# A change to a kernel

A Trainium2 kernel in raw Bass. Each change is traced through the code before it is run; then its result is given, and at the end why.

## The inputs

From the reference program:

~~~python
D_MODEL = 2048
BATCH = 1
SEQ = 256
DEPTH = 1
DEC_BATCH = 8
DEC_SEQ = 1
PAST_LEN = 2048
PAGE_SIZE = 128
N_QK_HEADS = 16
N_V_HEADS = 32
HEAD_K = 128
HEAD_V = 128
KEY_DIM = N_QK_HEADS * HEAD_K
VAL_DIM = N_V_HEADS * HEAD_V
QKV_DIM = 2 * KEY_DIM + VAL_DIM
QKV_CONV = 4
CHUNK = 64
SC_DIM = D_MODEL
SC_CONV = 3
D_FF = ((8 * D_MODEL // 3 + 255) // 256) * 256
PLE_DIM = 256
EPS = 1e-6
IN_SIZES = (KEY_DIM, KEY_DIM, VAL_DIM, VAL_DIM, N_V_HEADS, N_V_HEADS,
            SC_DIM, SC_DIM, SC_DIM, D_MODEL, D_MODEL)
IN_DIM = sum(IN_SIZES)
IN_SPLITS = tuple(int(s) for s in np.cumsum(IN_SIZES)[:-1])
kernel_name = "hybrid_gdn_shortconv_decode_step"
_drawn_inputs = setup_inputs
def setup_inputs(seed: int = 0) -> dict:
    key = jax.random.key(seed)
    ks = jax.random.split(key, 32)
    f32 = jnp.float32
    def nrm(k, shape, scale):
        return jax.random.normal(k, shape, f32) * scale
    def gain(k, shape):
        return 1.0 + 0.02 * jax.random.normal(k, shape, f32)
    return {
        "x_prompt": nrm(ks[0], (BATCH, SEQ, D_MODEL), 1.0),
        "x_sample": nrm(ks[1], (DEC_BATCH, DEC_SEQ, D_MODEL), 1.0),
        "state_gdn": nrm(ks[2], (DEPTH, DEC_BATCH, N_V_HEADS, HEAD_K, HEAD_V), 0.05),
        "state_qkv_conv": nrm(ks[3], (DEPTH, DEC_BATCH, QKV_CONV - 1, QKV_DIM), 1.0),
        "state_short_conv": nrm(ks[4], (DEPTH, DEC_BATCH, SC_CONV - 1, SC_DIM), 1.0),
        "p_prompt": nrm(ks[5], (DEPTH, BATCH, SEQ, PLE_DIM), 1.0),
        "p_sample": nrm(ks[6], (DEPTH, DEC_BATCH, DEC_SEQ, PLE_DIM), 1.0),
        "attn_norm": gain(ks[7], (DEPTH, D_MODEL)),
        "w_in": nrm(ks[8], (DEPTH, D_MODEL, IN_DIM), D_MODEL ** -0.5),
        "qkv_conv_w": nrm(ks[9], (DEPTH, QKV_CONV, QKV_DIM), QKV_CONV ** -0.5),
        "a_log": jnp.log(jax.random.uniform(ks[10], (DEPTH, N_V_HEADS), f32, 1.0, 16.0)),
        "dt_bias": nrm(ks[11], (DEPTH, N_V_HEADS), 0.1),
        "gdn_norm": gain(ks[12], (DEPTH, HEAD_V)),
        "w_gdn_out": nrm(ks[13], (DEPTH, VAL_DIM, D_MODEL), VAL_DIM ** -0.5),
        "sconv_w": nrm(ks[14], (DEPTH, SC_CONV, SC_DIM), SC_CONV ** -0.5),
        "w_sconv_out": nrm(ks[15], (DEPTH, SC_DIM, D_MODEL), SC_DIM ** -0.5),
        "w_o": nrm(ks[16], (DEPTH, D_MODEL, D_MODEL), D_MODEL ** -0.5),
        "ffn_norm": gain(ks[17], (DEPTH, D_MODEL)),
        "w_ffn_gate": nrm(ks[18], (DEPTH, D_MODEL, D_FF), D_MODEL ** -0.5),
        "w_ffn_up": nrm(ks[19], (DEPTH, D_MODEL, D_FF), D_MODEL ** -0.5),
        "w_ffn_down": nrm(ks[20], (DEPTH, D_FF, D_MODEL), D_FF ** -0.5),
        "ple_norm": gain(ks[21], (DEPTH, D_MODEL)),
        "w_ple_gate": nrm(ks[22], (DEPTH, D_MODEL, D_MODEL), D_MODEL ** -0.5),
        "w_ple_proj": nrm(ks[23], (DEPTH, PLE_DIM, D_MODEL), PLE_DIM ** -0.5),
        "final_norm": gain(ks[24], (D_MODEL,)),
    }
def setup_inputs(seed=0):
    import zlib
    import numpy as np
    out = dict(_drawn_inputs(seed))
    spreads = {}
    factors = {'gdn_norm': 8.0, 'ffn_norm': 4.616, 'ple_norm': 8.0, 'final_norm': 2.832}
    for name, (base, spread) in spreads.items():
        noise = np.random.default_rng([zlib.crc32(name.encode()), seed]).standard_normal(out[name].shape)
        drawn = base * np.exp(spread * noise) if base else spread * noise
        out[name] = __import__('jax').numpy.asarray(drawn.astype(out[name].dtype))
    for name, factor in factors.items():
        out[name] = (out[name] * factor).astype(out[name].dtype)
    return out
~~~

## The kernel

This version passes the check below. Parts that the changes do not touch are left out, as marked.

~~~python
from contextlib import ExitStack
import concourse.bass as bass
from concourse import mybir
F32 = mybir.dt.float32
F32R = mybir.dt.float32r
I8 = mybir.dt.int8
ALU = mybir.AluOpType
ACT = mybir.ActivationFunctionType
ds = bass.ds
P = 128
COLS = 256
KT = 4
# ... lines 13 to 22 left out
        self.sem, self.k = sem, 0
# ... lines 24 to 30 left out
    def __init__(self, rows, col, kts, rhs, tiles=2, kind="", arg=0, kt0=0, xready=None):
        self.rows, self.col, self.kts, self.rhs, self.tiles = rows, col, kts, rhs, tiles
        self.kind, self.arg, self.kt0, self.xready = kind, arg, kt0, xready
class Phase:
    def __init__(self, name, iters, pairs):
        self.name, self.iters, self.pairs = name, iters, pairs
        self.pieces = sum(len(q.kts) for q in pairs)
        assert iters == 1 or (self.pieces % RAW == 0 and len(pairs) % 2 == 0), name
def trunk(nc, I, O):
    D = I["w_in"].shape[1]
    T = I["x_prompt"].shape[1]
    NB = I["x_sample"].shape[0]
    N = T + NB
    DTL = D // P
# ... lines 45 to 52 left out
    PD = I["w_ple_proj"].shape[1]
# ... lines 54 to 58 left out
    NPB = DTL // 2
    QSCALE = float(P) ** -0.5
    BLK = T // P
# ... lines 62 to 83 left out
    ident = new("ident", [P, P])
# ... lines 85 to 110 left out
    S = new("S", [P, 4, P])
# ... lines 112 to 156 left out
    pp = at("pp", [P, DTL, N], F32, regT + 4 * DTL * N)
# ... lines 158 to 164 left out
    ssum = at("ssum", [P, BLK + 1, NPB], F32, regS + 17408 + 2112)
    rs = at("rs", [P, BLK + 1], F32, regS + 17408 + 2112 + 128)
    junk = at("junk", [P, BLK + 1, 2 * COLS], F32, regS + 17408 + 2112 + 256)
    assert regS + 17408 + 2112 + 256 + 8 * COLS * (BLK + 1) <= end
    gain = at("gain", [P, D], F32, regO)
    prow = at("prow", [P, BLK + 1, PD], F32, regS)
    phi = at("phi", [P, PD // P, N], F32R, regS + 4096)
    plo = at("plo", [P, PD // P, N], F32R, regS + 8192)
    yrow = at("yrow", [P, BLK + 1, D], F32, regO + 4 * DTL * N)
# ... lines 174 to 179 left out
    with ctx:
        bank = [ctx.enter_context(nc.psum_tensor(f"bank{i}", [P, 512], F32)) for i in range(8)]
        def sem(name):
            return ctx.enter_context(nc.semaphore(name))
        raw_loaded = [sem(f"raw_loaded{i}") for i in range(RAW)]
        hi_ready, lo_ready, piece_used = sem("hi_ready"), sem("lo_ready"), sem("piece_used")
        pair_free = [sem("pair_free0"), sem("pair_free1")]
        xhi_ready, xlo_ready = sem("xhi_ready"), sem("xlo_ready")
        sq_ready, sum_ready, mean_ready, rstd_ready = sem("sq_ready"), sem("sum_ready"), sem("mean_ready"), sem("rstd_ready")
# ... lines 189 to 220 left out
        fg_scaled, a_hi, a_ready = sem("fg_scaled"), sem("a_hi"), sem("a_ready")
        p_in, p_turned, pg_scaled, pg_done = sem("p_in"), sem("p_turned"), sem("pg_scaled"), sem("pg_done")
        acc_sq, acc_done, gain_in, ssum_set = sem("acc_sq"), sem("acc_done"), sem("gain_in"), sem("ssum_set")
# ... lines 224 to 230 stand in the diff
        wo = I["w_o"].rearrange("o (k p) n -> p (o k) n", p=P)
        wfg = I["w_ffn_gate"].rearrange("o (k p) n -> p (o k) n", p=P)
        wfu = I["w_ffn_up"].rearrange("o (k p) n -> p (o k) n", p=P)
        wfd = I["w_ffn_down"].rearrange("o (k p) n -> p (o k) n", p=P)
        wpg = I["w_ple_gate"].rearrange("o (k p) n -> p (o k) n", p=P)
        wpp = I["w_ple_proj"].rearrange("o (k p) n -> p (o k) n", p=P)
        X = (xhi, xlo)
        KTS = DTL // KT
        K4 = [KT] * KTS
        XR = {n: i * DTL for i, n in enumerate(("attn", "yb", "o0", "o1", "mix", "ffn"))}
        XR["ple_p"] = 6 * DTL
        XR["ple"] = 6 * DTL + PD // P
        def mk(rows, col, rhs, kind, arg=0, kts=K4, tiles=2, kt0=0, xr=None):
            return Pair(rows, col, kts, rhs, tiles, kind, arg, kt0, xr)
        def qkvpair(kind, gx):
            if kind[0] == "v":
                p = int(kind[1])
                return mk(win, lambda it, f=gx: 2 * KEY + f(it) * 512 + p * COLS, X, "qkv", ("v", p, gx), xr="attn")
            b = {"q": 0, "k": KEY}[kind]
            return mk(win, lambda it, f=gx: (f(it) + b // COLS) * COLS, X, "qkv", (kind, 0, gx), xr="attn")
        def zpair(p, gx):
            return mk(win, lambda it: Z0 + gx(it) * 512 + p * COLS, X, "z", (p, gx), xr="attn")
# ... lines 253 to 255 left out
        const = lambda n: (lambda it: n)
        def layer_pairs(gx):
            return [qkvpair(k, gx) for k in ("k", "q", "v0", "v1")] + [zpair(0, gx), spair("sc", SC0, gx), spair("sh", SH0, gx), zpair(1, gx)]
        phases = [
            Phase("first", 1, [mk(win, lambda it: A0, X, "ab", tiles=1, xr="attn")] + layer_pairs(const(0))),
            *[Phase(f"group{n}", 1, layer_pairs(const(n))) for n in range(1, NG)],
            Phase("last_group", 1, [spair("sb", SB0, const(i)) for i in range(6)]),
            Phase("sb", 1, [spair("sb", SB0, const(i)) for i in range(6, NPB)]),
            Phase("gates", NPB, [spair("gate", GA0, cur), spair("gate", GB0, cur)]),
            Phase("yb0", 1, [mk(wsc, lambda it, n=n: n * COLS, X, "yb", const(n), xr="yb") for n in range(4)]),
            Phase("yb1", 2, [mk(wsc, lambda it, n=n: (2 * it + 4 + n) * COLS, X, "yb", (lambda it, n=n: 2 * it + 4 + n), xr="yb") for n in range(2)]),
            Phase("ya0", 4, [mk(wga, lambda it, n=n: (2 * it + n) * COLS, X, "ya", (lambda it, n=n: 2 * it + n), xr="o0") for n in range(2)]),
            Phase("ya1", 4, [mk(wga, lambda it, n=n: (2 * it + n) * COLS, X, "ya", (lambda it, n=n: 2 * it + n), kt0=DTL, xr="o1") for n in range(2)]),
            Phase("wo", 1, [mk(wo, lambda it, n=n: n * COLS, X, "addh", const(n), xr="mix") for n in range(NPB)]),
# ... lines 270 to 273 left out
        assert sum(down) == HALF
        for half in range(2):
            for part, lo_, n_ in (("r", 0, FP - NB), ("s", FP - NB, NB)):
# ... lines 277 to 279 left out
                phases.append(Phase(name, n_ // 2 if part == "s" else 1, sum([[
                    mk(wfg, lambda it, gx=gx, r=r: (gx(it) + r) * COLS, X, "fg", (ax, half, r), xr="ffn"),
                    mk(wfu, lambda it, gx=gx, r=r: (gx(it) + r) * COLS, X, "fu", (ax, half, r), xr="ffn")]
# ... lines 283 to 290 stand in the diff
            pc += ph.pieces * ph.iters
            qc += len(ph.pairs) * ph.iters
        PIECES = pc
        by = {ph.name: ph for ph in phases}
        def mul(it, n, c):
            return it * n + c
        def walk(eng, work):
            for ph in phases:
# ... lines 299 to 305 left out
        def steps(table, ph, it, j):
            b = j - KTS if ph.name == "first" else j
            out = []
            for which, gr in (("prev", prev_of(ph, it)), ("cur", cur_of(ph, it))):
                if gr is not None:
# ... lines 311 to 315 left out
        MAKES = {"gates": "yb0", "yb1": "ya0", "ya0": "ya1", "ya1": "wo", "wo": "ffn0r", "down1": "pgate"}
        XKEY = {"yb0": "yb", "ya0": "o0", "ya1": "o1", "wo": "mix", "ffn0r": "ffn", "pgate": "ple"}
        GAIN = {"ffn0r": 320, "pgate": 336}
        XSRC = {"yb0": lambda kt: yb[:, kt, :], "ya0": lambda kt: o_all[:, kt, :], "ya1": lambda kt: o_all[:, DTL + kt, :],
                "wo": lambda kt: sgB[:, kt, :], "ffn0r": lambda kt: h[:, kt, :], "pgate": lambda kt: h[:, kt, :]}
        def makes(ph, it, j):
            i = j - (ph.pieces - 3)
# ... lines 323 to 328 stand in the diff
        def freed_all(eng, ph):
            n = ph.q0 + ph.iters * len(ph.pairs) - 1
# ... lines 331 to 342 left out
                    "prev": {0: ("r",), 2: ("e1",), 4: ("u1",), 6: ("s2", "olo"), 9: ("o",)},
                    "first": {6: ("exponents",), 7: ("lt",)}}
# ... lines 345 to 352 stand in the diff
            sp.dma_start(arow[:, :], I["attn_norm"][0].rearrange("(t p) -> t p", p=P)).then_inc(x_in[0], 16)
            for q in range(4):
# ... lines 355 to 358 left out
            def body(ph, it):
                j = 0
                for q in ph.pairs:
                    kt = q.kt0
                    for n in q.kts:
                        p = ph.p0 + j
                        if p >= RAW:
                            sp.wait_ge(lo_ready, mul(it, ph.pieces, p - RAW + 1))
                        sp.dma_start(raw[:, p % RAW, 0:n, :], q.rows[:, kt:kt + n, ds(q.col(it), COLS)]).then_inc(raw_loaded[p % RAW], 16)
                        kt += n
                        j += 1
            for ph in phases:
# ... lines 371 to 373 left out
            for q in range(4):
                c = slice(512 * q, 512 * q + 512)
                for b in (1, 0):
                    sp.wait_ge(y_out[b], q + 1)
                    sp.dma_start(yo[0, b * P:(b + 1) * P, c], yrow[:, b, c]).then_inc(out_stored, 16)
                if q == 1:
                    sp.wait_ge(y_out[BLK], 1)
                    sp.dma_start(O["y_sample"][:, 0, :], yrow[0:NB, BLK, :]).then_inc(out_stored, 16)
# ... lines 382 to 391 left out
        def _(pool):
# ... lines 393 to 429 left out
            def finish(grp):
                pool.wait_ge(sct_staged, grp + 1)
                pool.sem_inc(pool_passed, 1)
                pool.dma_start(O["sc_p"][0, 0, :, ds(grp * COLS, COLS)], stg2[0:2, :, :].rearrange("p a b -> p (a b)")[:, 0:COLS]).then_inc(sct_stored, 16)
                pool.dma_start(O["sc_s"][0, :, 1, ds(grp * COLS, COLS)], stg2[2:10, :, :].rearrange("p a b -> p (a b)")[:, 0:COLS]).then_inc(sct_stored, 16)
# ... lines 435 to 498 left out
            pool.wait_ge(piece_used, 8)
# ... lines 500 to 541 left out
            def squares_in(n):
                for i in range(1, NPB):
                    if n == 0 and i in (3, 5):
                        load(0, 0, (i - 3) // 2)
                    pool.wait_ge(acc_sq, NPB * n + i + 1)
                    pool.wait_ge(acc_done, (NPB - 1) * n + i - 1) if n or i > 1 else None
                    pool.tensor_tensor(acc[:, :, :], acc[:, :, :], et[:, 2 * (i % 2):2 * (i % 2) + 2, :], ALU.add).then_inc(acc_done, 1)
            squares_in(0)
            for c in range(2):
# ... lines 551 to 556 left out
                if c == 0:
                    for s in range(2):
                        pool.wait_ge(piece_used, by["down0"].p0 + 20 + 16 * s)
# ... lines 560 to 563 left out
            pool.memset(ssum[:, :, :], 1.0).then_inc(ssum_set, 1)
            squares_in(1)
            pool.dma_start(gain[:, :], I["final_norm"].partition_broadcast(P)).then_inc(gain_in, 16)
        @block.tensor
        def _(pe):
# ... lines 569 to 576 left out
            def acc_sums(n):
                pe.wait_ge(acc_done, (NPB - 1) * n)
                mm(bank[4][:, 0:N], ones[:, :], acc[:, 0, :], True, False)
                mm(bank[4][:, 0:N], ones[:, :], acc[:, 1, :], False, True).then_inc(sum_ready, 1)
            def turn_out(i):
                freed(pe, by["pgate"], 0, i)
                if i > 0:
                    pe.wait_ge(y_gained, i)
                for b in range(BLK + 1):
# ... lines 586 to 592 stand in the diff
                if t == 0:
# ... lines 594 to 600 stand in the diff
                B = bank
                heads = [slice(i * CH, i * CH + CH) for i in range(4)]
                def apply(out, vec_, c):
# ... lines 604 to 606 left out
                if slot == "kk":
# ... lines 608 to 612 left out
                    for n in range(4):
                        t = slice((n // 2) * CH, (n // 2 + 1) * CH)
                        pe.transpose(B[6][:, n * P:(n + 1) * P], sqk[:, 2 + n % 2, t], ident[:, :])
# ... lines 616 to 717 left out
            def extra(ph, it, j):
# ... lines 719 to 733 left out
                if ph.name == "first" and j == 9:
# ... lines 735 to 738 left out
                    for q in (Gc, prep[0:32, 3, :], prep[0:32, 5, :], prep[0:32, 6, :]):
                        for c in range(NCH):
                            src = q[:, c * CH:(c + 1) * CH]
                            pe.transpose(bank[7][:, n * 32:(n + 1) * 32], src, ident[0:32, 0:32])
# ... lines 743 to 760 left out
                elif ph.name == "yb0" and j == 2:
                    pe.wait_ge(d_ready, 1)
                    for i in range(2):
                        m = pe.transpose(bank[5][:, i * P:(i + 1) * P], so[:, 0, :, :].rearrange("p a b -> p (a b)")[:, i * P:(i + 1) * P], ident[:, :])
# ... lines 765 to 774 stand in the diff
            def turn_vec():
                pe.wait_ge(v_in, 16 * 10)
                pe.wait_ge(h_copied, DTL // 2)
                pe.wait_ge(h_copied_odd, DTL // 2)
                for i in range(3):
                    r = 113 if i == 2 else P
                    m = pe.transpose(bank[5][:, i * P:i * P + r], vrow[0:r, i, :], ident[0:r, 0:r])
                m.then_inc(vec_turned, 1)
            def turn_states(batch):
# ... lines 784 to 789 left out
                for n, u in enumerate(range(5 * batch, min(5 * batch + 5, DTL))):
                    m = pe.transpose(b[:, 96 * n:96 * n + 96], st_rows[:, u, :], ident[0:96, 0:96])
                if batch == 3:
                    for u in range(4):
                        m = pe.transpose(b[:, 96 + 64 * u:160 + 64 * u], sc_rows[:, u, :], ident[0:64, 0:64])
                m.then_inc(st_turned, 1)
# ... lines 796 to 806 stand in the diff
                                sl = (ph.p0 + j + i) % SPLIT
                                for k in range(KT):
                                    kt = KT * i + k
                                    out = bank[2 * par + t][:, 0:N]
# ... lines 811 to 814 left out
                                if t == 1:
                                    m.then_inc(piece_used, 1)
                            if t == 0:
                                m.then_inc(half_done, 1)
                                turn_out(NPB - 2)
                        continue
                    kt, last = 0, sum(q.kts) - 1
                    for m_ in q.kts:
                        if q.rhs[0] is ahi:
                            pe.wait_ge(a_ready, FP * int(q.xready[3:]) + (kt + m_ + 1) // 2)
                        else:
                            pe.wait_ge(xlo_ready, XR[q.xready] + kt + m_)
                        pe.wait_ge(lo_ready, piece(ph, it, j))
# ... lines 828 to 834 stand in the diff
                                m = mm(out, w[1], q.rhs[0][:, kt + k, :], False, kt + k == last)
                        m.then_inc(piece_used, 1)
# ... lines 837 to 839 left out
            def work(when, ph, it):
                if when == "body":
                    return body(ph, it)
                if ph.name == "first":
                    pe.wait_ge(ident_ready, 1)
                    for _ in range(12):
                        mm(bank[7][:, 0:P], ident[:, :], ident[:, :])
                    pe.wait_ge(x_in[0], 16 * (BLK + 2))
                    pe.transpose(bank[7][:, 0:DTL], arow[:, :], ident[0:DTL, 0:DTL]).then_inc(vec_turned, 1)
                    for kt in range(DTL):
# ... lines 850 to 855 left out
                        for b in range(BLK):
                            pe.transpose(bank[kt % 8][:, b * P:(b + 1) * P], xrow[:, b, kt * P:(kt + 1) * P], ident[:, :])
                        pe.transpose(bank[kt % 8][:, T:N], xrow[0:NB, BLK, kt * P:(kt + 1) * P], ident[0:NB, 0:NB]).then_inc(x_turned, 1)
# ... lines 859 to 864 left out
        def _(act):
# ... lines 866 to 877 left out
            def split(n, at_, cnt):
                act.wait_ge(raw_loaded[at_ % RAW], n)
                if at_ >= SPLIT:
                    act.wait_ge(piece_used, cnt - SPLIT)
                act.activation(whi[:, at_ % SPLIT, :, :], raw[:, at_ % RAW, :, :], ACT.Copy).then_inc(hi_ready, 1)
            def split_ahead(ph, it, j):
                at_ = ph.p0 + j + AHEAD
                if ph is phases[-1] and at_ >= PIECES:
                    return
                split(it * (ph.pieces // RAW * 16) + 16 * (at_ // RAW + 1), at_, it * ph.pieces + at_ + 1)
            def acc_square(ph, i):
                n = NORM["ffn0r" if ph.name == "wo" else "pgate"] - 1
                freed(act, ph, 0, i)
                if i > 2:
                    act.wait_ge(acc_done, (NPB - 1) * n + i - 2)
                dst = acc[:, :, :] if i == 0 else et[:, 2 * (i % 2):2 * (i % 2) + 2, :]
                act.activation(dst, h[:, 2 * i:2 * i + 2, :], ACT.Square).then_inc(acc_sq, 1)
            def out_squares(i):
                act.wait_ge(y_turned, i + 1)
                if i == 0:
                    act.wait_ge(ssum_set, 1)
# ... lines 899 to 905 stand in the diff
                    freed_all(act, by["sb"])
                elif name == "ya0" and i == 0:
                    act.wait_ge(so_done, 1)
                elif name in ("wo", "ffn0r", "pgate"):
                    n = by[made_by].q0 + 2 * i + 1
                    for m in (n - 1, n):
                        act.wait_ge(pair_free[m % 2], m // 2 + 1)
                if made_by == "down1":
                    act.wait_ge(piece_used, by["down1"].p0)
                else:
                    act.wait_ge(piece_used, by[name].p0 - 3 + i)
                for kt in range(KT * i, KT * i + KT):
                    scale = {"scale": vec[:, GAIN[name] + kt:GAIN[name] + kt + 1]} if name in GAIN else {}
                    act.activation(xhi[:, kt, :], XSRC[name](kt), ACT.Copy, **scale).then_inc(xhi_ready, 1)
            def gdn(slot, gr):
                flat = lambda v: v.rearrange("p c t -> p (c t)")
                if slot == "qsq":
                    act.wait_ge(silu_done, 4 * gr + 2)
                    act.activation(sq_hi[:, 0, :].rearrange("p (b t) -> p b t", b=2), sqk[:, 0:2, 0:T], ACT.Square)
                    act.activation(QK[:, 1, :].rearrange("p (b t) -> p b t", b=2), sqk[:, 0:2, 0:T], ACT.Square).then_inc(g["qsq"], 1)
# ... lines 926 to 938 left out
                elif slot == "kcopy":
                    act.wait_ge(g["kk"], gr + 1)
                    for n in range(4):
                        m = act.activation(Tt[:, 0, n * P:(n + 1) * P], bank[6][:, n * P:(n + 1) * P], ACT.Square,
                                           accum_out=ksum[:, n // 2, n % 2:n % 2 + 1])
                    m.then_inc(g["ksq"], 1)
                    act.activation(kTok[:, :, :, :].rearrange("p a b c -> p (a b c)"), bank[6][:, :], ACT.Copy).then_inc(g["kcopied"], 1)
                elif slot == "ncopy":
                    act.wait_ge(g["nturned"], gr + 1)
                    act.activation(Nn[:, 0, :], bank[5][:, :], ACT.Copy)
                    act.activation(Nn[:, 1, :], bank[6][:, :], ACT.Copy).then_inc(g["ncopied"], 1)
# ... lines 950 to 964 left out
                elif slot in ("t0c", "f0c"):
                    act.wait_ge(g[{"t0c": "t0", "f0c": "pe0"}[slot]], gr + 1)
                    act.activation(cs[:, 0, :], bank[6][:, :], ACT.Copy).then_inc(g[slot], 1)
                elif slot in ("t1c", "f1c"):
                    act.wait_ge(g[{"t1c": "t1", "f1c": "pe1"}[slot]], gr + 1)
                    act.activation(cs[:, 1, :], bank[5][:, :], ACT.Copy).then_inc(g[slot], 1)
                elif slot == "s1c":
                    act.wait_ge(g["s1"], gr + 1)
                    act.wait_ge(rows_left, gr + 1)
                    act.activation(S[:, :, :].rearrange("p a b -> p (a b)"), bank[5][:, :], ACT.Copy).then_inc(g["s1c"], 1)
# ... lines 975 to 979 left out
                elif slot == "osq":
                    act.wait_ge(g["o1"], gr + 1)
                    act.activation(vTok[:, 1, :, :].rearrange("p b c -> p (b c)"), bank[7][:, :], ACT.Copy)
                    act.activation(sq_hi[:, 1, :], bank[7][:, :], ACT.Square)
                    act.activation(PT[:, 1, :], bank[7][:, :], ACT.Square).then_inc(g["osq"], 1)
# ... lines 985 to 991 left out
                elif slot == "sct":
                    act.wait_ge(sct_turned, gr + 2)
                    act.wait_ge(rows_left, gr + 1)
                    act.activation(stg2[0:10, :, :].rearrange("p a b -> p (a b)")[:, 0:COLS], bank[6][0:10, 0:2 * P], ACT.Copy).then_inc(sct_staged, 1)
            def decay_rows():
# ... lines 997 to 1000 left out
                for c in range(NCH):
                    m = act.activation(prep[R, 6, c * CH:(c + 1) * CH], Gc[:, c * CH:(c + 1) * CH], ACT.Exp,
# ... lines 1003 to 1009 stand in the diff
                if q.kind == "ab":
                    freed(act, ph, it, qi)
# ... lines 1012 to 1021 left out
                elif q.kind == "z":
                    p, gx = q.arg
# ... lines 1024 to 1026 left out
                    for t in range(2):
                        m = act.activation(o_all[:, ds(gx(it) * 4 + 2 * p + t, 1), :].rearrange("p a b -> p (a b)"), bk[t][:, 0:N], ACT.Silu)
                    free(m)
                elif q.kind == "qkv":
                    kind, p, gx = q.arg
# ... lines 1032 to 1041 left out
                elif q.kind == "sh":
                    act.wait_ge(sconv_done, q.arg(it) + 1)
                    for t in range(2):
                        row = yb[:, ds(q.arg(it) * 2 + t, 1), :].rearrange("p a b -> p (a b)")
                        act.activation(row[:, 0:T], cacc[:, t, 0:T], ACT.Copy)
                        m = act.activation(row[:, T:N], cacc[:, t, T + 3::4], ACT.Copy)
                    m.then_inc(yb_ready, 1)
                elif q.kind == "gate":
                    dst = (sgA, sgB)[qi]
                    act.wait_ge(gate_scaled, it * 2 + qi + 1)
                    for t in range(2):
                        m = act.activation(dst[:, ds(it * 2 + t, 1), :].rearrange("p a b -> p (a b)"), bk[t][:, 0:N], ACT.Sigmoid)
                    free(m)
                elif q.kind == "fg":
                    ax, half, r = q.arg
                    act.wait_ge(fg_scaled, ax(it) + (half * FP + r + 1))
                    for t in range(2):
                        m = act.activation(et[:, t, :], bk[t][:, 0:N], ACT.Silu)
                    free(m)
                elif q.kind == "fu":
                    ax, half, r = q.arg
                    freed(act, ph, it, qi)
                    for t in range(2):
# ... lines 1065 to 1078 stand in the diff
                elif q.kind == "pg":
                    act.wait_ge(pg_scaled, q.arg(it) + 1)
                    for t in range(2):
                        m = act.activation(et[:, t, :], bk[t][:, 0:N], ACT.Sigmoid)
                    m.then_inc(pg_done, 1)
            def extra(ph, it, j):
# ... lines 1085 to 1089 left out
                if ph.name == "down1" and it * ph.pieces + j == 25:
                    act.wait_ge(p_turned, 1)
                    for k in range(PD // P):
                        act.activation(phi[:, k, :], bank[5 + k][:, 0:N], ACT.Copy).then_inc(xhi_ready, 1)
                if ph.name == "first" and j == 6:
                    decay_rows()
                for b in ((j - 5,) if j in (5, 6) else (2, 3) if j == 7 else ()) if ph.name == "first" else ():
                    nu = min(5, DTL - 5 * b)
                    act.wait_ge(st_turned, b + 1)
                    m = act.activation(cst[:, :, :].rearrange("p (q u) r -> p q u r", q=4)[:, :, 5 * b:5 * b + nu, :],
                                       bank[5 + b % 3][:, 0:96 * nu].rearrange("p (u q r) -> p q u r", u=nu, q=4), ACT.Copy)
                    if b == 3:
# ... lines 1102 to 1119 stand in the diff
                    act.wait_ge(g["o"], NG + 1)
                    act.activation(sq2[:, 0, :, :], smp[:, 0:2 * HK, :], ACT.Square).then_inc(smp_sq, 1)
                elif ph.name == "sb" and j == 2:
                    act.wait_ge(smp_rec, 1)
                    act.activation(sq2[:, 1, :, :], sq2[:, 1, :, :], ACT.Sqrt).then_inc(smp_root, 1)
                elif ph.name == "yb0" and j == 2:
                    act.wait_ge(d_turned, 1)
                    act.activation(dTs[:, :, :].rearrange("p a b -> p (a b)"), bank[5][:, 0:2 * P], ACT.Copy).then_inc(d_rows, 1)
                    act.activation(so[:, 3, :, :], so[:, 2, :, :], ACT.Square).then_inc(smp_sq, 1)
# ... lines 1129 to 1131 left out
                elif ph.name in ("ffn0s", "ffn1s") and j % 8 in (2, 3, 4, 5):
# ... lines 1133 to 1135 left out
                    for i in range(4 * quarter, 4 * quarter + 4):
                        m = act.activation(sS[:, s, i, :], sS[:, s, i, :], ACT.Copy,
                                           scale=bc[:, ds(it * 2 + (s + 1), 1), 16 * c + i:16 * c + i + 1].rearrange("p a b -> p (a b)"))
                    m.then_inc(n_scaled, 1)
            def soon(ph, qi):
                q = ph.pairs[qi]
                return ph.name != "first" and q.kind == "qkv" and q.arg[0] == "k"
            def work(when, ph, it):
# ... lines 1144 to 1162 left out
                if name == "first":
                    act.wait_ge(vec_ready, 1)
                    for kt in range(DTL):
                        if kt % 2 == 1:
                            act.wait_ge(x_turned, kt + 1)
                            act.activation(hpro[:, kt, :], bank[kt % 8][:, 0:N], ACT.Copy).then_inc(h_copied_odd, 1)
# ... lines 1169 to 1171 left out
                        act.activation(xhi[:, kt, :], hpro[:, kt, :], ACT.Copy, scale=vec[:, 304 + kt:305 + kt]).then_inc(xhi_ready, 1)
# ... lines 1173 to 1180 left out
                elif name == "ffn1r":
                    act.wait_ge(piece_used, ph.p0)
# ... lines 1183 to 1185 left out
            act.wait_ge(mean_ready, 4)
            act.activation(rs[:, :], rs[:, :], ACT.Sqrt).then_inc(rstd_ready, 1)
            act.wait_ge(rstd_ready, 4)
            act.wait_ge(y_gained, NPB)
            for q in range(4):
                c = slice(512 * q, 512 * q + 512)
                act.activation(yrow[:, 0, c], yrow[:, 0, c], ACT.Copy, scale=rs[:, 0:1]).then_inc(y_out[0], 1)
        @block.vector
        def _(dve):
# ... lines 1195 to 1206 left out
            def norm_split(xr, gain, psum=False):
# ... lines 1208 to 1214 left out
                for kt in range(DTL):
                    if psum and kt + 1 < DTL:
                        copy(kt + 1)
                    dve.wait_ge(xhi_ready, xr + kt + 1)
# ... lines 1219 to 1224 left out
            def plain_split(xr, src, n=DTL, dst=(xhi, xlo)):
                for kt in range(n):
                    dve.wait_ge(xhi_ready, xr + kt + 1)
# ... lines 1228 to 1237 left out
            def norm_mean(n):
                dve.wait_ge(sum_ready, n + 1)
                mine.inc(dve.tensor_scalar(rstd[:, :], bank[4][:, 0:N], 1.0 / D, EPS, ALU.mult, ALU.add))
                mine.settle(dve)
                dve.reciprocal(rstd[:, :], rstd[:, :]).then_inc(mean_ready, 1)
                dve.wait_ge(rstd_ready, n + 1)
            def out_gains(i):
                if i == 0:
                    dve.wait_ge(gain_in, 16)
# ... lines 1247 to 1253 stand in the diff
                return v
            def gdn(slot, gr):
                hd = lambda i: gr * 4 + i
# ... lines 1257 to 1390 left out
            def state_diagonals():
                R = slice(0, 32)
                dve.wait_ge(rows_ready, 1)
                I32 = ident[R, 0:32]
                dve.tensor_scalar(dgs[:, 0, :], I32, prep[R, 5, T - 1:T], None, ALU.mult)
                for b in range(NB):
                    dve.tensor_scalar(dgs[:, 1 + b, :], I32, prep[R, 8, b:b + 1], None, ALU.mult)
# ... lines 1398 to 1408 stand in the diff
                        dve.wait_ge(pg_done, NPB + t)
                        mine.inc(dve.tensor_tensor(et[:, t, :], et[:, t, :], pp[:, DTL - 2 + t, :], ALU.mult))
                        mine.settle(dve)
                        free(dve.tensor_tensor(h[:, DTL - 2 + t, :], h[:, DTL - 2 + t, :], et[:, t, :], ALU.add))
                    return
                dve.wait_ge(piece_used, piece(ph, it, j - 1)) if q.kind != "pp" else None
                B = [b[:, 0:N] for b in bk]
                if q.kind == "ab":
                    R = slice(0, 32)
                    free(dve.tensor_tensor(prep[0:64, 0, :], bk[0][0:64, 0:N], rstd[0:64, :], ALU.mult))
# ... lines 1419 to 1425 left out
                elif q.kind == "qkv":
                    kind, p, gx = q.arg
# ... lines 1428 to 1446 left out
                    dve.wait_ge(pair_free[par], it * (len(ph.pairs) // 2) + (n // 2 + 1))
                    conv(0, 4, lambda j_, t: first_tile + (64 * j_ + t), conv_done)
                elif q.kind == "sc":
                    dve.wait_ge(rows_left, q.arg(it) + 1)
# ... lines 1451 to 1453 left out
                    dve.wait_ge(pair_free[par], it * (len(ph.pairs) // 2) + (n // 2 + 1))
# ... lines 1455 to 1458 left out
                elif q.kind == "sh":
# ... lines 1460 to 1469 left out
                    dve.wait_ge(pair_free[par], it * (len(ph.pairs) // 2) + (n // 2 + 1))
# ... lines 1471 to 1481 left out
                elif q.kind in ("gate", "fg", "pg"):
                    for t in range(2):
                        m = dve.tensor_tensor(B[t], B[t], rstd[:, :], ALU.mult)
                    m.then_inc({"gate": gate_scaled, "fg": fg_scaled, "pg": pg_scaled}[q.kind], 1)
# ... lines 1486 to 1491 left out
                    elif q.kind == "pg":
                        dve.wait_ge(pg_done, q.arg(it) + 1)
# ... lines 1494 to 1536 left out
            def extra(ph, it, j):
# ... lines 1538 to 1551 left out
                elif ph.name == "first" and j == 2:
                    for b in range(BLK + 1):
                        r = P if b < BLK else NB
                        dve.wait_ge(sq_ready, b + 1)
                        m = dve.tensor_scalar(xdiag[0:r, b, 0:r], ident[0:r, 0:r], xsum[0:r, b:b + 1], None, ALU.mult)
# ... lines 1557 to 1561 left out
                if ph.name == "first" and j == 9:
# ... lines 1563 to 1569 left out
                    dve.tensor_copy(bc[:, 0:16, :].rearrange("p a b -> p (a b)"), bank[5][:, :])
                    mine.inc(dve.tensor_copy(bc[:, 16, :], bank[6][:, 0:32]))
                    mine.settle(dve)
# ... lines 1573 to 1582 stand in the diff
                    mine.inc(dve.tensor_scalar(f, bank[5][:, 0:256], EPS, None, ALU.add))
                    mine.settle(dve)
                    dve.reciprocal(f, f).then_inc(smp_rec, 1)
# ... lines 1586 to 1653 left out
            dve.reciprocal(rs[:, :], rs[:, :]).then_inc(mean_ready, 1)
            dve.wait_ge(rstd_ready, 4)
            dve.wait_ge(y_gained, NPB)
            for q in range(4):
                c = slice(512 * q, 512 * q + 512)
                dve.tensor_scalar(yrow[:, 1, c], yrow[:, 1, c], rs[:, 1:2], None, ALU.mult).then_inc(y_out[1], 1)
                if q == 1:
                    dve.tensor_scalar(yrow[0:NB, BLK, :], yrow[0:NB, BLK, :], rs[0:NB, BLK:BLK + 1], None, ALU.mult).then_inc(y_out[BLK], 1)
# ... lines 1662 to 1664 left out
def kernel(**inputs):
# ... lines 1666 to 1669 left out
    arrays, I = {}, {}
    for name in _INS:
        a = np.ascontiguousarray(inputs[name])
        arrays[f"in_{name}"] = a
        I[name] = nc.dram_tensor(f"in_{name}", a.shape, mybir.dt.from_np(a.dtype), kind="ExternalInput").ap()
    one, T, D = inputs["x_prompt"].shape
    depth, NB, HV, DK, DV = inputs["state_gdn"].shape
# ... lines 1677 to 1684 left out
~~~

## The check

Each version is built for the chip and then run in the instruction-level simulator with its race detector on. The run must end, and the outputs must be finite and agree with the reference within bounds. A version can fail by a data race, a semaphore race, a deadlock, NaN or inf, wrong values, a read of memory that it has not written, or a refusal by the build. The simulator fills memory that was never written with NaN and refuses most reads of bytes that still belong to an earlier tile. The race detector takes semaphore waits and drains, with what follows from them, as order. Queue order serves between TensorE's matmuls and transposes, except in the row-tile case below; on another engine it does not order a compute instruction's write after an earlier compute instruction's read, whatever the distance. It also counts as data races, when nothing orders them, two engines on one PSUM bank and 32-partition quadrant, reads included; two matmuls from different row tiles of one tiling mode into one bank and quadrant; and two Pool instructions in which different Q7 cores both read or both write the same 16 partitions, the cores being counted from each operand's start partition. A wait on an engine's compute instruction covers its earlier compute instructions. Most reads of SBUF or PSUM bytes last written under another tensor's name are refused, padding included.

## Change 1, to the kernel above

~~~diff
--- before.py
+++ after.py
@@ -224,7 +224,7 @@
         y_turned, y_squared, y_gained = (sem(n) for n in ("y_turned", "y_squared", "y_gained"))
         y_out = [sem("y_out0"), sem("y_out1"), sem("y_out2")]
         out_stored, states_shifted = sem("out_stored"), sem("states_shifted")
-        half_done = sem("half_done")
+        half_done, pp_free = sem("half_done"), sem("pp_free")
         win = I["w_in"].rearrange("o (k p) n -> p (o k) n", p=P)
         wga = I["w_gdn_out"].rearrange("o (k p) n -> p (o k) n", p=P)
         wsc = I["w_sconv_out"].rearrange("o (k p) n -> p (o k) n", p=P)
@@ -283,8 +283,9 @@
                     for r in range(2 if part == "s" else n_)], [])))
             phases.append(Phase(f"down{half}", 1, [mk(wfd, lambda it, n=n: n * COLS, A, "addh", const(n),
                                                       kts=down, kt0=half * HALF, xr=f"act{half}") for n in range(NPB)]))
-        phases.append(Phase("pproj", 1, [mk(wpp, lambda it, n=n: n * COLS, (phi, plo), "pp", const(n), kts=[PD // P], xr="ple_p") for n in range(NPB)]))
-        phases.append(Phase("pgate", 1, [mk(wpg, lambda it, n=n: n * COLS, X, "pg", const(n), xr="ple") for n in range(NPB)]))
+        phases.append(Phase("pgate", 1, sum([[
+            mk(wpp, lambda it, n=n: n * COLS, (phi, plo), "pp", const(n), kts=[PD // P], xr="ple_p"),
+            mk(wpg, lambda it, n=n: n * COLS, X, "pg", const(n), xr="ple")] for n in range(NPB)], [])))
         pc = qc = 0
         for ph in phases:
             ph.p0, ph.q0 = pc, qc
@@ -323,6 +324,10 @@
             return (MAKES[ph.name], i) if ph.name in MAKES and it == ph.iters - 1 and i >= 0 else (None, 0)
         def piece(ph, it, j):
             return it * ph.pieces + (ph.p0 + j + 1)
+        def pair_of(ph, qi):
+            return ph.q0 + (qi // 2 if ph.name == "pgate" else qi)
+        def proj_end(qi):
+            return KTS * (qi // 2) + qi // 2 + 1
         def freed(eng, ph, it, i):
             n = ph.q0 + i
             eng.wait_ge(pair_free[n % 2], it * (len(ph.pairs) // 2) + (n // 2 + 1))
@@ -345,8 +350,10 @@
         NORM = {"first": 0, "ffn0r": 1, "pgate": 2}
         SUMMED = ("wo", "down1")
         def turned_at(ph, j, lag):
-            i = (j - lag) // 4
-            return i if ph.name == "pgate" and j >= lag and (j - lag) % 4 == 0 and i < NPB - 1 else None
+            i = (j - lag) // (KTS + 1)
+            return i if ph.name == "pgate" and j >= lag and (j - lag) % (KTS + 1) == 0 and i < NPB - 1 else None
+        def turn_bank(b):
+            return bank[5 + b][:, 0:COLS] if b < BLK else bank[5][0:NB, COLS:2 * COLS]
         block = ctx.enter_context(nc.Block())
         @block.sync
         def _(sp):
@@ -586,7 +593,7 @@
                     r = P if b < BLK else NB
                     for t in range(2):
                         c = P * t
-                        m = pe.transpose(bank[5 + b][0:r, c:c + P], h[:, 2 * i + t, b * P:b * P + r], ident[:, :])
+                        m = pe.transpose(turn_bank(b)[0:r, c:c + P], h[:, 2 * i + t, b * P:b * P + r], ident[:, :])
                 m.then_inc(y_turned, 1)
             def turn_half(t):
                 pe.wait_ge(pair_free[(by["pgate"].q0 + NPB - 1) % 2], (by["pgate"].q0 + NPB - 1) // 2 + 1 + t)
@@ -594,7 +601,7 @@
                     pe.wait_ge(y_gained, NPB - 1)
                 for b in range(BLK + 1):
                     r = P if b < BLK else NB
-                    m = pe.transpose(bank[5 + b][0:r, P * t:P * t + P], h[:, DTL - 2 + t, b * P:b * P + r], ident[:, :])
+                    m = pe.transpose(turn_bank(b)[0:r, P * t:P * t + P], h[:, DTL - 2 + t, b * P:b * P + r], ident[:, :])
                 if t == 1:
                     m.then_inc(y_turned, 1)
             def gdn(slot, gr):
@@ -765,10 +772,12 @@
                     m.then_inc(d_turned, 1)
                 elif ph.name == "first" and j == 3:
                     row_sums()
-                elif ph.name in ("ffn0r", "pgate") and j == 2:
+                elif (ph.name, j) in (("ffn0r", 2), ("pgate", 3)):
+                    if ph.name == "pgate":
+                        pe.wait_ge(pp_free, 1)
                     acc_sums(NORM[ph.name])
-                elif turned_at(ph, j, 6) is not None:
-                    turn_out(turned_at(ph, j, 6))
+                elif turned_at(ph, j, 8) is not None:
+                    turn_out(turned_at(ph, j, 8))
                 elif ph.name == "yb0" and j == 4:
                     pe.wait_ge(smp_sq, 2)
                     mm(bank[7][:, 0:256], ones[:, :], so[:, 3, :, :].rearrange("p a b -> p (a b)")).then_inc(smp_sum, 1)
@@ -796,11 +805,18 @@
             def body(ph, it):
                 j = 0
                 for qi, q in enumerate(ph.pairs):
-                    n = ph.q0 + qi
+                    n = pair_of(ph, qi)
                     par = n % 2
-                    if n >= 2:
+                    banks = bank[2 * par], bank[2 * par + 1]
+                    if q.kind == "pp":
+                        banks = bank[4], bank[7]
+                        if qi == 2:
+                            pe.wait_ge(mean_ready, NORM["pgate"] + 1)
+                        if qi > 0:
+                            pe.wait_ge(pp_free, qi // 2)
+                    elif n >= 2:
                         pe.wait_ge(pair_free[par], it * (len(ph.pairs) // 2) + n // 2)
-                    if ph.name == "pgate" and qi == NPB - 1:
+                    if q.kind == "pg" and qi == 2 * NPB - 1:
                         for t in range(2):
                             for i in range(KTS):
                                 pe.wait_ge(lo_ready, piece(ph, it, j + i))
@@ -828,7 +844,7 @@
                         sl = (ph.p0 + j) % SPLIT
                         for t in range(q.tiles):
                             for k in range(m_):
-                                out = bank[2 * par + t][:, 0:N]
+                                out = banks[t][:, 0:N]
                                 w = (whi[:, sl, k, t * P:(t + 1) * P], wlo[:, sl, k, t * P:(t + 1) * P])
                                 mm(out, w[0], q.rhs[0][:, kt + k, :], kt + k == 0, False)
                                 mm(out, w[0], q.rhs[1][:, kt + k, :], False, False)
@@ -899,7 +915,7 @@
                 c = slice(COLS * (i % 2), COLS * (i % 2) + COLS)
                 for b in range(BLK + 1):
                     r = P if b < BLK else NB
-                    act.activation(junk[0:r, b, c], bank[5 + b][0:r, 0:COLS], ACT.Square, accum_out=ssum[0:r, b, i:i + 1]).then_inc(y_squared, 1)
+                    act.activation(junk[0:r, b, c], turn_bank(b)[0:r, :], ACT.Square, accum_out=ssum[0:r, b, i:i + 1]).then_inc(y_squared, 1)
             def hi_group(name, i):
                 made_by = {v: k for k, v in MAKES.items()}[name]
                 if name == "yb0" and i == 0:
@@ -1003,7 +1019,7 @@
                                        scale=-1.0, bias=Gc[:, (c + 1) * CH - 1:(c + 1) * CH])
                 m.then_inc(rows_ready, 1)
             def evac(q, ph, it, qi):
-                n = ph.q0 + qi
+                n = pair_of(ph, qi)
                 par = n % 2
                 bk = bank[2 * par], bank[2 * par + 1]
                 free = lambda m: m.then_inc(pair_free[par], 1)
@@ -1065,14 +1081,14 @@
                         m = act.activation(ahi[:, ds((ax(it) + r) * 2 + t, 1), :], et[:, 2 + t, :].unsqueeze(1), ACT.Copy)
                     m.then_inc(a_hi, 1)
                 elif q.kind == "pp":
-                    act.wait_ge(piece_used, piece(ph, it, qi))
-                    for t in range(2):
-                        m = act.activation(pp[:, 2 * q.arg(it) + t, :], bk[t][:, 0:N], ACT.Copy)
-                    free(m)
+                    act.wait_ge(piece_used, ph.p0 + proj_end(qi))
+                    for t in range(2):
+                        m = act.activation(pp[:, 2 * q.arg(it) + t, :], bank[4 + 3 * t][:, 0:N], ACT.Copy)
+                    m.then_inc(pp_free, 1)
                 elif q.kind == "addh":
                     if ph.name in SUMMED and qi < NPB - 1:
                         acc_square(ph, qi)
-                elif q.kind == "pg" and qi == NPB - 1:
+                elif q.kind == "pg" and qi == 2 * NPB - 1:
                     for t in range(2):
                         act.wait_ge(pg_scaled, NPB + t)
                         act.activation(et[:, t, :], bk[t][:, 0:N], ACT.Sigmoid).then_inc(pg_done, 1)
@@ -1102,18 +1118,18 @@
                         m = act.activation(csc[:, :, :].rearrange("p (q u) r -> p q u r", q=4),
                                            bank[5][:, 96:352].rearrange("p (u q r) -> p q u r", u=4, q=4), ACT.Copy)
                     m.then_inc(st_ready, 1)
-                if turned_at(ph, j, 7) is not None:
-                    out_squares(turned_at(ph, j, 7))
-                elif ph.name in ("ffn0r", "pproj") and j == 0:
+                if turned_at(ph, j, 9) is not None:
+                    out_squares(turned_at(ph, j, 9))
+                elif ph.name in ("ffn0r", "pgate") and j == 0:
                     acc_square(by["wo" if ph.name == "ffn0r" else "down1"], NPB - 1)
-                elif ph.name in NORM and j < 4:
+                elif ph.name in NORM and j < 4 or ph.name == "pgate" and j == 4:
                     if ph.name == "first":
                         if j < BLK + 1:
                             r = P if j < BLK else NB
                             if j:
                                 act.wait_ge(sq_ready, j)
                             act.activation(sqr[0:r, :], xrow[0:r, j, :], ACT.Square, accum_out=xsum[0:r, j:j + 1]).then_inc(sq_ready, 1)
-                    if j == 3:
+                    if j == (4 if ph.name == "pgate" else 3):
                         act.wait_ge(mean_ready, NORM[ph.name] + 1)
                         act.activation(rstd[:, :], rstd[:, :], ACT.Sqrt).then_inc(rstd_ready, 1)
                 elif ph.name == "sb" and j == 0:
@@ -1247,7 +1263,7 @@
                 for b in range(BLK + 1):
                     r = P if b < BLK else NB
                     dve.wait_ge(y_squared, (BLK + 1) * i + b + 1)
-                    m = dve.tensor_tensor(yrow[0:r, b, COLS * i:COLS * i + COLS], bank[5 + b][0:r, 0:COLS], gain[0:r, COLS * i:COLS * i + COLS], ALU.mult)
+                    m = dve.tensor_tensor(yrow[0:r, b, COLS * i:COLS * i + COLS], turn_bank(b)[0:r, :], gain[0:r, COLS * i:COLS * i + COLS], ALU.mult)
                 m.then_inc(y_gained, 1)
             def col(t, *i):
                 v = t[(slice(None), *i[:-1], ds(i[-1], 1))]
@@ -1398,11 +1414,11 @@
                     m = dve.tensor_scalar(dgs[:, 1 + NB + b, :], I32, prep[R, 3, T + b:T + b + 1], None, ALU.mult)
                 m.then_inc(diag_ready, 1)
             def evac(q, ph, it, qi, j):
-                n = ph.q0 + qi
+                n = pair_of(ph, qi)
                 par = n % 2
                 bk = bank[2 * par], bank[2 * par + 1]
                 free = lambda m: m.then_inc(pair_free[par], 1)
-                if q.kind == "pg" and qi == NPB - 1:
+                if q.kind == "pg" and qi == 2 * NPB - 1:
                     for t in range(2):
                         dve.wait_ge(*((half_done, 1), (piece_used, piece(ph, it, j - 1)))[t])
                         dve.tensor_tensor(bk[t][:, 0:N], bk[t][:, 0:N], rstd[:, :], ALU.mult).then_inc(pg_scaled, 1)
@@ -1573,10 +1589,10 @@
                     mine.inc(dve.tensor_tensor(tok[:, 4, :, :], tok[:, 4, :, :], tok[:, 1, :, :], ALU.mult))
                     mine.settle(dve)
                     dve.sem_inc(tok_ready, 1)
-                elif ph.name in NORM and j == 3:
+                elif ph.name in NORM and j == (4 if ph.name == "pgate" else 3):
                     norm_mean(NORM[ph.name])
-                elif turned_at(ph, j, 7) is not None:
-                    out_gains(turned_at(ph, j, 7))
+                elif turned_at(ph, j, 9) is not None:
+                    out_gains(turned_at(ph, j, 9))
                 elif ph.name == "sb" and j == 1:
                     dve.wait_ge(smp_sum, 1)
                     f = sq2[:, 1, :, :].rearrange("p a b -> p (a b)")
~~~

### Trace

1. The hunks, in order.
- Adds semaphore `pp_free`.
- Merges `pproj` into `pgate`: 16 pairs pp0, pg0, pp1, pg1 and so on, with 8·(1+4) = 40 pieces.
- Adds `pair_of` (q0 + qi//2 in `pgate`) and `proj_end` (5·(qi//2)+1).
- `turned_at` gets period 5. New `turn_bank`: bank5[:, 0:256], bank6[:, 0:256], and bank5[0:8, 256:512] for the sample rows in place of bank7.
- `turn_out` and `turn_half` transpose into `turn_bank`.
- PE `extra`: `acc_sums` at pgate j=3 behind `pp_free>=1`; `turn_out` lag 8.
- PE `body`: pp pairs write bank4 and bank7, with waits on `mean_ready` and `pp_free`; the last-pg test becomes qi==15.
- The matmul output comes from `banks[t]`.
- ACT `out_squares` reads `turn_bank`. ACT `evac` uses `pair_of`; pp reads bank4 and bank7 and increments `pp_free` instead of `pair_free`.
- ACT `extra`: lag 9, `acc_square` at pgate j=0, Sqrt at j=4.
- DVE `out_gains` reads `turn_bank`; `evac` uses `pair_of`; `norm_mean` at j=4; lag 9.

2. Numbers. D=2048, DTL=16, KTS=4, NPB=8, BLK=2, N=264, PD//P=2. Piece j of `pgate`: pp_i sits at j=5i and pg_i at 5i+1 to 5i+4. The total piece count is unchanged. The phase has iters 1, so the assert holds.

3. `pair_free` counts. pp no longer frees, so the pg pairs are numbered q0..q0+7 straight after down1, and `pair_of(2i+1)` = q0+i. Old q0 dropped by 8, which keeps the parity. PE waits for `pair_free[par] >= n//2` with it=0, which is the free of pair n−2: down1 pair 6 for pg0, pg5 for pg7. `freed(pe, by["pgate"], 0, i)` uses q0+i, that is pg_i, and `turn_half` uses q0+7. Both agree with the new numbering. The inflated `qc` has no later phase to affect. The body of `freed_all` is left out; its one printed call names `sb`.

4. Banks 4 and 7 for pp. ACT waits for `piece_used >= p0 + 5i+1`: p0+1 for i=0, p0+6 for i=1, p0+36 for i=7. Each is the 1-based number of piece j=5i. PE waits `pp_free >= qi//2` before pp_i, which covers ACT's second copy of pp_{i−1} and thereby the first. Does pp0 overwrite something still being read? The last printed bank4 reader is `norm_mean(1)` in ffn0r, whose `mean_ready` feeds ACT's Sqrt and the whole FFN chain that PE later waits on. The down1 reads at j=25 use `bank[5 + k]` for k in 0 and 1, so banks 5 and 6 only. Other users of bank7 in the FFN phases are not printed.

5. `acc_sums(2)` into bank4 at j=3. It follows `pp_free>=1`, so ACT's read of pp0 is complete. DVE `norm_mean(2)` waits `sum_ready >= 3`, reads bank4, settles, and the reciprocal raises `mean_ready` to 3. PE at qi==2 waits `mean_ready >= 3` before pp1 writes bank4. The fourth increment comes from the tail reciprocal on `rs`, after DVE work that depends on PE passing this wait, so 3 has only one source. ACT's pp1 read follows pp1's matmuls and so follows DVE's read. Bank4 is ordered throughout.

6. Deadlock at the start of `pgate`? PE at j=3 needs ACT's evac of pp0 and `acc_done >= 14`. The latter needs `acc_square(down1, 7)` at ACT j=0, which needs only down1's last free and earlier Pool adds. ACT's evac of pp0 needs piece 0 only. Where ACT places evac relative to `split_ahead` is left out. In the old code pp pairs also had one piece each and were evacuated through a `piece_used` wait, and a split waits only for a piece SPLIT back. DVE's `norm_mean` at j=4 needs PE at j=3, whose pieces up to 3 need `lo_ready` values that DVE produced before reaching j=4. Then ACT's Sqrt at j=4 waits for DVE, and DVE waits for `rstd_ready >= 3`. PE at j=5 waits for `mean_ready >= 3`, which DVE's reciprocal raises before its `rstd_ready` wait. The DVE scaling of pg0 comes after piece 4, so after `rstd` is final. No cycle shows in the printed lines.

7. Branch order in `extra`. `turned_at(ph, j, 9)` fires at j=9, 14, …, 39 for i=0..6; lag 8 fires at j=8, …, 38. Neither meets j=0, 3 or 4. The expression `A and j<4 or pgate and j==4` parses as intended. For pgate j=1..3 ACT does nothing in that branch.

8. Turn timing. `turn_out(i)` at j=5i+8 is the third piece of pg_{i+1}; the old 4i+6 was also the third piece. The reads at 5i+9 are the fourth piece, as 4i+7 was. At i=6, j=38 falls inside pg7, whose special path calls `turn_out(NPB - 2)` itself and skips the generic loop, as j=30 did before. PE at 5i+10 waits for `pp_free >= i+2`, from pp_{i+1} at piece 5i+5, long past.

9. Two engines on bank5? The Trainium skill, PSUM — Partial Sum Buffer, states that two engines on one bank and quadrant collide, reads against reads included, even on disjoint columns. Before the change b=0, 1, 2 used banks 5, 6, 7. ACT `out_squares(i)` increments `y_squared` once per b, and DVE `out_gains(i)` waits `y_squared >= 3i+b+1`. For i=0:
- ACT reads bank5[0:128, 0:256], and `y_squared` becomes 1.
- DVE passes its wait for 1 and reads bank5[0:128, 0:256].
- ACT meanwhile reads bank6, then for b=2 reads bank5[0:8, 256:512], which lies in quadrant 0.
DVE's b=0 read covers quadrant 0 of bank5. Is it ordered with ACT's b=2 read? DVE waited only for value 1, while ACT's b=2 instruction produces value 3. In the other direction, ACT's printed waits are `y_turned >= i+1` and `ssum_set`, both before the loop, and the loop body holds no wait. `y_turned` follows `y_gained >= i`, which covers DVE's round i−1 only. The printed lines of `out_gains` before its loop hold the `gain_in` wait, and the diff context runs straight into the loop. Nothing orders the two reads, so this is a bank conflict at j=9, repeated for every i.

10. Remaining places. The PE transposes into bank5 for b=0 and b=2 all take `h[:, …]` over 128 partitions with the full `ident`, so they share one row tile and queue order serves. Output [0:8, 256+c : 384+c] stays inside the 512 columns. `turn_out(i)` waits `y_gained >= i`, which covers ACT's three reads through DVE's wait for 3i. `pp[:, 2i+t]` is written at the pp_i evac, earlier on ACT's queue than the Sigmoid that raises `pg_done`, which DVE waits for. The hi_group wait `piece_used >= by["down1"].p0` is unaffected. The DVE evac of the non-last pg is partly left out.

11. Weighing. Counts, bank4 and bank7 close on printed waits, and no deadlock appears before j=9. The ACT read of bank5 quadrant 0 for b=2 and the DVE read of bank5 for b=0 have no semaphore path between them on any schedule. The forecast is a data race, a PSUM bank conflict on bank5 at the first `out_squares` and `out_gains`.

Verdict before the run: it fails with a data race (chance of passing: 4 in 100).

### Result

The version failed with a data race.

~~~text
PsumBankConflict: PSUM bank conflict (core 0): DVE READ(bank5) and the earlier Activation READ(bank5) both use PSUM bank 5, partitions 0-31, and nothing orders them: the earlier instruction is Activation instruction #1831 and engine DVE is only synchronized with Activation instructions through #1829.
Prior Instruction I-29610 : ACT Activation out=[dt.float32@junk_126_set+1024:[[1536, 8], [1, 256]], dt.float32@ssum_124_set+16:[[24, 8], [1, 1]]] in=[dt.float32@bank5_set+256:[[512, 8], [1, 256]], 0, 1, 0] func=ActivationFunctionType.Square  update:S[y_squared]++1
Current Instruction I-34331 : DVE TensorTensor wait:S[y_squared]>=1 out=[dt.float32@yrow_131_set:[[6144, 128], [1, 256]]] in=[dt.float32@bank5_set:[[512, 128], [1, 256]], dt.float32@gain_127_set:[[2048, 128], [1, 256]]] op=AluOpType.mult 
~~~

## Trying a fix

Step 9 found this. Activation #1831, reading `bank5_set+256` on 8 partitions, is `out_squares(0)` at b=2; the DVE read of `bank5_set` is `out_gains(0)` at b=0, whose wait `y_squared>=1` covers only #1829. Its wait must count all three squares of round i.

~~~diff
--- before.py
+++ after.py
@@ -1263,5 +1263,5 @@
                 for b in range(BLK + 1):
                     r = P if b < BLK else NB
-                    dve.wait_ge(y_squared, (BLK + 1) * i + b + 1)
+                    dve.wait_ge(y_squared, (BLK + 1) * (i + 1))
                     m = dve.tensor_tensor(yrow[0:r, b, COLS * i:COLS * i + COLS], turn_bank(b)[0:r, :], gain[0:r, COLS * i:COLS * i + COLS], ALU.mult)
                 m.then_inc(y_gained, 1)
~~~

Each DVE read of round i now follows ACT's third read, at `y_squared` 3i+3. ACT's next round follows `y_turned`, which PE raises after `y_gained`, so both directions are ordered. ACT issues its three squares without any wait inside the loop, so no cycle appears. The count reaches 24 at i=7. The remaining risk is a later fault hidden by this one, in left-out lines such as the buffers now live throughout `pgate`. Chance of passing: 87 in 100.

The patched version passed the check.

The run confirms the order on bank 5; the patched version was not run on a chip. The patch cures the fault and gives up the overlap of DVE's reads with ACT's squares in a round. The three follow from ACT's printed order: with both bank 5 squares first in `out_squares`, 3i+2 would do for DVE's bank 5 reads. The forecast's hidden risk guessed at left-out lines.

## Why change 1 failed

The deciding rule comes from the Trainium skill, PSUM — Partial Sum Buffer: two engines on one bank and quadrant collide, even when both read and the columns are disjoint. In the passing kernel the same wait sufficed because `bank[5 + b]` gave each b its own bank.

A chip would be harmed when the reads overlap: that page reports `PSUM_COLLISION` and mostly wrong data for colliding readers (this kernel not run on a chip).

The trace in hindsight. Step 9 decided it and named the pair that the message reports. Step 4 rested on left-out lines for other users of bank 7, step 6 on the unprinted placement of evac against `split_ahead`, and steps 3 and 10 on the body of `freed_all` and part of the DVE evac. The patched version alters only the wait in `out_gains` and passes, so those doubts are settled for the simulator check, not for the chip. The trace named no second fault.

To carry over. When a change packs two outputs that had separate PSUM banks into one bank, list every PE, ACT and DVE access to that bank and quadrant in issue order. Check that every two of them on different engines are ordered one way or the other: a per-item wait must cover each access of the other engine to that bank and quadrant that is not ordered after the waiting one, not only its access to the same columns.
